# A change to a kernel

A Trainium2 kernel in raw Bass. Each change is traced through the code before it is run; then its result is given, and at the end why.

## The inputs

From the reference program:

~~~python
D_MODEL = 1024
BATCH = 1
SEQ = 256
DEPTH = 2
DEC_BATCH = 8
DEC_SEQ = 1
PAST_LEN = 1024
PAGE_SIZE = 128
N_MIXERS = 2
N_CONV_LAYERS = (DEPTH + 1) // 2
N_ATTN_LAYERS = DEPTH // 2
PLE_DIM = 256
EPS = 1e-6
D_CONV = D_MODEL
CONV_WIDTH = 31
N_HEADS = 16
QK_NOPE_DIM = 64
QK_ROPE_DIM = 32
V_HEAD_DIM = 64
Q_LORA = 384
KV_LORA = 256
ROPE_THETA = 10000.0
ATTN_SCALE = 1.0 / math.sqrt(QK_NOPE_DIM + QK_ROPE_DIM)
Q_BLOCK = 128
N_GROUPS = 4
EXPERTS_PER_GROUP = 8
N_EXPERTS = N_GROUPS * EXPERTS_PER_GROUP
TOP_K = 2
D_EXPERT = 256
kernel_name = "hybrid_conv_mla_hmoe_decode_step"
~~~

The reference program's inputs, by name, type and shape:

~~~text
x_prompt: float32 [1, 256, 1024]
x_sample: float32 [8, 1, 1024]
p_prompt: float32 [2, 1, 256, 256]
p_sample: float32 [2, 8, 1, 256]
state_conv: float32 [1, 8, 30, 1024]
cache_ckv: float32 [80, 1, 128, 256]
cache_kpe: float32 [80, 1, 128, 32]
page_table: int32 [8, 8]
norm_mix: float32 [2, 1024]
norm_ffn: float32 [2, 1024]
norm_final: float32 [1024]
conv_w_pw1: float32 [1, 1024, 2048]
conv_b_pw1: float32 [1, 2048]
conv_w_dw: float32 [1, 31, 1024]
conv_b_dw: float32 [1, 1024]
conv_ln_g: float32 [1, 1024]
conv_ln_b: float32 [1, 1024]
conv_w_pw2: float32 [1, 1024, 1024]
mla_w_dq: float32 [1, 1024, 384]
mla_g_q: float32 [1, 384]
mla_w_uq: float32 [1, 384, 1536]
mla_w_dkv: float32 [1, 1024, 288]
mla_g_kv: float32 [1, 256]
mla_w_uk: float32 [1, 256, 16, 64]
mla_w_uv: float32 [1, 256, 16, 64]
mla_w_o: float32 [1, 1024, 1024]
moe_w_group: float32 [2, 1024, 4]
moe_b_group: float32 [2, 4]
moe_w_expert: float32 [2, 1024, 32]
moe_b_expert: float32 [2, 32]
moe_w_gate: float32 [2, 32, 1024, 256]
moe_w_up: float32 [2, 32, 1024, 256]
moe_w_down: float32 [2, 32, 256, 1024]
ple_w_in: float32 [2, 256, 1024]
ple_g: float32 [2, 1024]
ple_w_gate: float32 [2, 1024, 1024]
~~~

## The kernel

This version passes the check below. Parts that the changes do not touch are left out, as marked.

~~~python
from contextlib import ExitStack
import numpy as np
import concourse.bass as bass
from concourse import mybir
F32 = mybir.dt.float32
I32 = mybir.dt.int32
U32 = mybir.dt.uint32
ALU = mybir.AluOpType
ACT = mybir.ActivationFunctionType
AX = mybir.AxisListType
P = 128
D = 1024
KD = D // P
TP, TS = 256, 8
T = TP + TS
TILES = [(0, 128), (128, 128), (256, TS)]
EPS = 1e-6
CW = 31
E, G, EG = 32, 4, 8
F = 256
FK = F // P
U = 32
NSTAT = 5
NSING = E - 2
NPR = NSING // 2 + 2
NGR = (NPR + 1) // 2
NSLOTS = 2 * U * NPR
FAR = 8192.0
NWIN = 2 * T // U
PLE = 256
H, DN, DR, DV = 16, 64, 32, 64
QL, KL = 384, 256
KQ, KK = QL // P, KL // P
PAGES, PAGE = 8, 128
PAST = PAGES * PAGE
SB = 4
# ... lines 37 to 43 left out
C_ID, C_ONE, C_TRI, C_ROT, C_COS, C_SIN = 0, 128, 256, 384, 512, 512 + T
# ... lines 45 to 62 left out
UW = 288
SW = (TQ - 1) * NQ + TP
PAIRS = KD // 2
SAMPLE_AT = [3, 5, 7, 9]
HK = DN + DR
# ... lines 68 to 76 stand in the diff
def pair_of(e):
    return e // 2 if e < NSING else e - NSING + NSING // 2
# ... lines 79 to 88 left out
G_PG1 = G_MOE1 + NMOE
NPIECE = G_PG1 + 4
# ... lines 91 to 96 stand in the diff
for _name, _c in [("n0", 8), ("ln", 8), ("n1", 8), ("n2", 8), ("n3", 8), ("q", KQ), ("kv", KK), ("n4", 8), ("n5", 8),
                  ("n6", 8)]:
    NORMS.append(_name if _name != 'ln' else 'lnv')
    SQ[_name] = _n
# ... lines 101 to 130 left out
def build(nc, a, out):
    NPOOL = a["cache_ckv"].shape[0]
    with ExitStack() as ctx:
        def sb(name, shape, dt=F32):
            return ctx.enter_context(nc.sbuf_tensor(name, shape, dt))
        def sem(name):
            return ctx.enter_context(nc.semaphore(name))
        ring = sb("ring", [P, NSLOT, SLOT])
        cst = sb("cst", [P, C_ALL])
        hT = sb("hT", [P, KD, T])
        xn_sq = sb("xn_sq", [P, 2, KD, T])
        xnT, sq = xn_sq[:, 0], xn_sq[:, 1]
# ... lines 143 to 148 left out
        rstd = sb("rstd", [P, T])
        pages = sb("pages", [1, TS * PAGES], I32)
        arena = sb("arena", [P, ARENA])
        bank = [ctx.enter_context(nc.psum_tensor(f"bank{i}", [P, 512], F32)) for i in range(8)]
        def place(at, *shape):
            n = int(np.prod(shape))
            v = arena[:, at:at + n]
            if len(shape) == 2:
                v = v.rearrange("p (a b) -> p a b", a=shape[0])
            elif len(shape) == 3:
                v = v.rearrange("p (a b c) -> p a b c", a=shape[0], b=shape[1])
            return v, at + n
        uT, q = place(0, KD, UW)
# ... lines 162 to 167 stand in the diff
        shifted = []
        for _ in range(2):
# ... lines 170 to 172 left out
        XR, q = place(0, 3, D)
        S, q = place(q, 2, 3, P)
        xe, q = place(q, 2, KD, P)
# ... lines 176 to 183 stand in the diff
        gtmp, q = place(q, T)
# ... lines 185 to 211 left out
        windows = sb("windows", [P, NWIN])
# ... lines 213 to 218 stand in the diff
        oT, q = place(q, KD, T)
        wukT = oT.rearrange("p a b -> p (a b)")[:, 0:KD * KL].rearrange("p (a b) -> p a b", a=KD)
# ... lines 221 to 262 left out
        ones = cst[:, C_ONE:C_ONE + P]
# ... lines 264 to 271 left out
        s_uk = sem("in_ukT")
# ... lines 273 to 278 stand in the diff
        s_dve = sem("dve_steps")
        s_pl = sem("pool_steps")
        s_zc = sem("centred_chunks")
        s_zn = sem("normed_chunks")
# ... lines 283 to 288 stand in the diff
        s_hot = sem("pair_masks")
# ... lines 290 to 300 left out
        s_tr = sem("hidden_turned")
# ... lines 302 to 308 left out
        s_ple = sem("h_embedded")
        s_gb = sem("gates_done")
        x_ids, x_w, x_code, x_diag, x_bc, x_S, x_ga, x_xe, x_gu, x_sg, x_hid, x_tr, x_ht, x_dn, x_out, x_gate, x_cb, x_add, \
            x_next = ([sem(f"x{i}_{n}") for i in range(2)] for n in
# ... lines 313 to 325 left out
        def open_bank(pe, key):
            b = turn[0] % 8
            turn[0] += 1
            taken[key] = (b, used[b])
            if used[b]:
                pe.wait_ge(free[b], used[b])
            used[b] += 1
            return bank[b]
        def is_full(key):
            return full[taken[key][0]]
        def arrive(eng, key):
            b, u = taken[key]
            eng.wait_ge(full[b], u + 1)
            return bank[b]
        def is_free(key):
            return free[taken[key][0]]
        def freed(eng, key):
            b, u = taken[key]
            eng.wait_ge(free[b], u + 1)
        def slot(g):
            return ring[:, g % NSLOT, :]
        def landed(eng, g):
            eng.wait_ge(w_in[g % NSLOT], arrivals(g))
# ... lines 349 to 357 left out
        def expert_landed(eng, l, e, c):
            if e in (3, 4):
                eng.wait_ge(s_aside[e, c], 16 * (l + 1))
            else:
                landed(eng, G_MOE[l] + RING_AT[e, c])
        def cols_of(j):
# ... lines 364 to 370 stand in the diff
                arrive(eng, ("taps", 2 * (p - 2) + 1))
            for b in blocks:
                for r in range(NQ):
                    eng.dma_start(shifted[p % 2][CG * r:CG * (r + 1), b],
                                  uT[CG * b:CG * (b + 1), 2 * p:2 * p + 2, r:r + SW]).then_inc(s_u4[p % 2], 16)
        block = ctx.enter_context(nc.Block())
        mm = nc.tensor.matmul
        tr = nc.tensor.transpose
        @block.tensor
        def _(pe):
            pe.wait_ge(s_cst, 16)
            def sum_squares(key, src, n, base):
                ps = open_bank(pe, key)
                for k in range(n):
# ... lines 385 to 390 stand in the diff
                    if wait:
# ... lines 392 to 398 stand in the diff
                    w = slot(g).rearrange("p (k f) -> p k f", k=KD)
                    landed(pe, g)
                    def wait(k):
                        if c == 0 and kind == 0:
# ... lines 403 to 408 stand in the diff
                    ps = open_bank(pe, ("taps", c))
# ... lines 410 to 414 left out
                    t.then_inc(is_full(("taps", c)), 1)
# ... lines 416 to 429 left out
            means(range(KD // 2, KD)).then_inc(is_full("lnm"), 1)
            sum_squares("lnv", sq, KD, SQ["ln"])
            for m in range(KD):
                g = G_PW2 + m // 2
                w = slot(g).rearrange("p (k f) -> p k f", k=KD)
# ... lines 435 to 441 stand in the diff
                for i, (t0, n) in enumerate(TILES):
                    for k in range(KD):
                        if i == 0:
                            pe.wait_ge(s_xn, KD * norm + k + 1)
                        t = mm(ps[0:n, i * (G + E):(i + 1) * (G + E)], xnT[:, k, t0:t0 + n], wr[:, l, k, :],
                               start=(k == 0), stop=(k == KD - 1))
                t.then_inc(is_full(("router", l)), 1)
                ps = open_bank(pe, ("inv", l))
                pe.wait_ge(s_inv, NORMS.index("n1" if l == 0 else "n4") + 1)
                for i, (t0, n) in enumerate(TILES):
                    t = mm(ps[0:n, i:i + 1], rstd[0:1, t0:t0 + n], ones[0:1, 0:1], start=True, stop=True)
                t.then_inc(is_full(("inv", l)), 1)
                for i, (t0, n) in enumerate(TILES):
                    for hf in range(2):
# ... lines 456 to 458 left out
                        t.then_inc(is_full(("row", l, i, hf)), 1)
# ... lines 460 to 498 left out
                def gate_up(q):
                    es, r = experts_of(q), q % 2
                    for h in range(2):
                        pe.wait_ge(s_xe[h], gb + q // 2 + 1)
                    if q >= 2:
                        pe.wait_ge(s_ht, pb + q - 1)
                    for e in sorted(set(es)):
                        for c in range(2):
                            expert_landed(pe, l, e, c)
                    w = [expert_gu(l, e) for e in es]
                    for k in range(KD):
                        for i in range(2):
                            x = xe[:, q // 2 % 2, k, 64 * r + U * i:64 * r + U * (i + 1)]
                            for c in range(2):
                                p0 = U * (2 * i + c)
                                t = mm(bank[2 + r][p0:p0 + U, 0:F].rearrange("p (c f) -> p c f", c=2), x,
                                       w[i][:, :, k * F + c * P:k * F + (c + 1) * P], start=(k == 0),
                                       stop=(k == KD - 1))
                    t.then_inc(s_gu, 1)
                def turn_hid(q):
                    pe.wait_ge(s_hid, pb + q + 1)
                    tr(bank[2 + q % 2][:, F:F + P], hid[:, q % 2, :], ident).then_inc(s_tr, 1)
# ... lines 521 to 538 left out
                def combine(j):
# ... lines 540 to 542 left out
                    at = KD * (gb + j)
                    for k in range(KD):
                        if k < 4 and j:
                            pe.wait_ge(s_add, at)
                        if k >= 4:
                            pe.wait_ge(s_add, at + k - 3)
# ... lines 549 to 551 left out
                for j in range(NGR - 1):
# ... lines 553 to 556 left out
                    else:
                        for i, key in enumerate(("slot1", "slot2", "gate1", "gate2")):
# ... lines 559 to 563 left out
                            t.then_inc(is_full((key, l)), 1)
                    turn_hid(a)
                    down(a)
# ... lines 567 to 573 stand in the diff
                    pe.wait_ge(s_add, KD * (gb + NGR - 1))
                    for i in range(2):
# ... lines 576 to 579 left out
                    with pe.Fori(0, NWIN) as w:
# ... lines 581 to 593 left out
                        for c in range(2):
                            t = mm(bank[3][:, c * U:(c + 1) * U], hid[0:U, c, :], ident[0:U, 0:U], start=True, stop=True)
                        t.then_inc(x_tr[l], 1)
                        pe.wait_ge(x_ht[l], w + 1)
# ... lines 598 to 604 stand in the diff
                        pe.wait_ge(x_gate[l], w + 1)
                        for k in range(KD):
                            if k >= 2:
# ... lines 608 to 629 stand in the diff
                return slot(G_DQ + k // 4)[:, 0:4 * QL].rearrange("p (k f) -> p k f", k=4)[:, k % 4, :]
# ... lines 631 to 641 stand in the diff
            chunk("krot", 1, lambda k: cst[:, C_ROT:C_ROT + P], lambda k: kr)
            uq = [slot(G_UQ + k) for k in range(KQ)]
            for k in range(KQ):
                landed(pe, G_UQ + k)
            for c in range(4):
                chunk(("qp", c), KQ, lambda k: uq[k][:, H * DN + c * P:H * DN + (c + 1) * P], lambda k: cqT[:, k, :],
                      wait=(lambda k: pe.wait_ge(s_cq, k + 1)) if c == 0 else None)
# ... lines 649 to 657 left out
            def keys(c):
                chunk(("kn", c), KK, lambda k: uk[:, k, c * P:(c + 1) * P], lambda k: ckvT[:, k, 0:TP], cols=TP,
                      wait=(lambda k: pe.wait_ge(s_ck, k + 1)) if c == 0 else None)
# ... lines 661 to 797 left out
            t.then_inc(is_full("so"), 1)
# ... lines 799 to 801 left out
            for m in range(KD):
                g = G_WO + m // 2
# ... lines 804 to 814 stand in the diff
        @block.vector
        def _(dve):
# ... lines 817 to 821 left out
            def inverse_root(key, n):
                ps = arrive(dve, key)
                v.tensor_scalar(rstd[:], ps[:, 0:T], 1.0 / n, EPS, ALU.mult, ALU.add).then_inc(is_free(key), 1)
                dve.wait_ge(s_rs, NORMS.index(key) + 1)
                v.reciprocal(rstd[:], rstd[:]).then_inc(s_inv, 1)
                dve.wait_ge(s_inv, NORMS.index(key) + 1)
            def norm(key, gain, col):
                inverse_root(key, D)
                for k in range(KD):
                    v.scalar_tensor_tensor(out=xnT[:, k, :], in0=hT[:, k, :], scalar=vcol(gain, col + k), in1=rstd[:],
                                           op0=ALU.mult, op1=ALU.mult).then_inc(s_xn, 1)
            def gained(gain, col, k):
                v.tensor_scalar(xnT[:, k, :], hT[:, k, :], vcol(gain, col + k), None, ALU.mult).then_inc(s_xn, 1)
# ... lines 835 to 850 stand in the diff
            dve.wait_ge(s_zero, 2)
            tap = wdw[:].rearrange("p (j k) -> p k j", k=KD)
# ... lines 853 to 864 stand in the diff
                step(v.reduce_sum(zT[:, c, TP:T], ctmp, AX.X))
                v.tensor_scalar(zT[:, c, TP:T], zT[:, c, TP:T], vcol("conv_b_dw", c), None, ALU.add)
            def prompt_taps(c):
                ps = arrive(dve, ("taps", c))
                v.tensor_scalar(zT[:, c, 0:TP], ps[:, 0:TP], vcol("conv_b_dw", c), None, ALU.add)\
                 .then_inc(is_free(("taps", c)), 1)
            for p in range(PAIRS):
# ... lines 872 to 878 stand in the diff
                    prompt_taps(2 * p - 1)
# ... lines 880 to 882 left out
            v.tensor_scalar(mu, ps[:, 0:T], 1.0 / D, None, ALU.mult).then_inc(is_free("lnm"), 1)
# ... lines 884 to 887 left out
                v.tensor_tensor(zT[:, k, :], zT[:, k, :], mu, ALU.subtract).then_inc(s_zc, 1)
# ... lines 889 to 895 stand in the diff
                    rt[n] for n in ("L", "gl8", "gmx", "em", "G32", "emx", "M1", "M2", "M", "pos", "ex", "eidx", "gidx",
                                    "gsum", "den", "w", "slots", "ge"))
                iota = cst[:, C_IOTA:C_IOTA + E]
                n3 = G + E
# ... lines 900 to 905 left out
                v.tensor_copy(rcol[0:TS, 2:3], inv[0:TS, 2:3]).then_inc(is_free(("inv", l)), 1)
# ... lines 907 to 911 left out
                t.then_inc(is_free(key), 1)
# ... lines 913 to 1003 left out
            def moe(l):
# ... lines 1005 to 1013 left out
                def hidden(q):
                    dve.wait_ge(s_sg, pb + q + 1)
                    if q >= 2:
                        dve.wait_ge(s_tr, pb + q - 1)
                    v.tensor_tensor(hid[:, q % 2, :], sg[:, q % 2, :], bank[2 + q % 2][:, P:2 * P], ALU.mult)\
                     .then_inc(s_hid, 1)
# ... lines 1020 to 1028 left out
                def add(j, k):
                    dve.wait_ge(s_cb, KD * (gb + j) + k + 1)
                    v.tensor_tensor(hT[:, k, :], hT[:, k, :], bank[CBANK[k % 4]][:, 0:T], ALU.add).then_inc(s_add, 1)
                window_in(0)
                for j in range(NGR - 1):
# ... lines 1034 to 1038 left out
                    hidden(b)
                    window_in(j + 1)
# ... lines 1041 to 1052 stand in the diff
                    if k:
                        dve.wait_ge(s_add, KD * (gb + NGR - 1) + k)
                        gained("ple_g", KD * l, k - 1)
            def general(l):
# ... lines 1057 to 1060 left out
                def coded(ins):
                    made[0] += 1
# ... lines 1063 to 1068 stand in the diff
                coded(v.reduce_sum(cnt[:], by_expert, AX.X))
                coded(v.tensor_tensor_scan(swap[:], ones[:, 0:E], cnt[:], 0.0, ALU.mult, ALU.add))
# ... lines 1071 to 1098 left out
                with dve.Fori(0, NWIN) as w:
# ... lines 1100 to 1115 left out
                    v.tensor_copy(xe[:, 1, :, 0:U], bank[0][:, 0:KD * U].rearrange("p (k n) -> p k n", k=KD))\
                     .then_inc(x_xe[l], 1)
                    dve.wait_ge(x_sg[l], w + 1)
# ... lines 1119 to 1125 stand in the diff
                         .then_inc(x_add[l], 1)
                    v.tensor_scalar(code[:], code[:], -float(U), None, ALU.add)
# ... lines 1128 to 1151 stand in the diff
                v.tensor_tensor(cqr[:, m, :], ps[:, 0:T], rstd[:], ALU.mult).then_inc(is_free(("cq", m)), 1)
            for m in range(KK):
                ps = arrive(dve, ("kv", m))
                v.tensor_tensor(kvr[:, m, :], ps[:, 0:T], rstd[:], ALU.mult).then_inc(is_free(("kv", m)), 1)
            ps = arrive(dve, "kpe")
            v.tensor_tensor(kr, ps[:, 0:T], rstd[:], ALU.mult).then_inc(is_free("kpe"), 1)
# ... lines 1158 to 1265 left out
            def sample_latent(B):
# ... lines 1267 to 1270 left out
                t.then_inc(is_free(("st", B)), 1)
# ... lines 1272 to 1291 left out
            sample_latent(1)
# ... lines 1293 to 1299 stand in the diff
            inverse_root("n5", D)
# ... lines 1301 to 1303 left out
        def _(act):
# ... lines 1305 to 1309 left out
            act.dma_start(stT, a["stateT"]).then_inc(s_st, 16)
# ... lines 1311 to 1313 left out
            def squares(name, src, n, ready, at=0):
                for k in range(n):
                    ready(k)
                    s.activation(sq[:, at + k, :], src[:, k, :], ACT.Square).then_inc(s_sq, 1)
            def root(key):
                freed(act, key)
                s.activation(rstd[:], rstd[:], ACT.Sqrt).then_inc(s_rs, 1)
            def h_ready(key):
                return lambda k: freed(act, key + (k,))
            squares("n0", hT, KD, lambda k: act.wait_ge(s_x, 16))
# ... lines 1324 to 1326 left out
                shift_blocks(act, p, range(NQ // 2, NQ))
# ... lines 1328 to 1339 stand in the diff
            for k in range(KD):
                act.wait_ge(s_zn, k + 1)
                s.activation(zT[:, k, :], zT[:, k, :], ACT.Silu, bias=vcol("conv_ln_b", k),
                             scale=vcol("conv_ln_g", k)).then_inc(s_zs, 1)
            squares("n1", hT, KD, h_ready(("pw2",)))
            root("n1")
            def moe(l):
                ex = rt["ex"]
                for i, (t0, n) in enumerate(TILES):
                    for hf in range(2):
# ... lines 1350 to 1356 left out
                        s.mul(XR[0:n, i, :].rearrange("t (k p) -> t p k", k=KD)[:, 64 * hf:64 * hf + 64, :],
                              ps[0:n, :].rearrange("t (p k) -> t p k", k=KD), rcol[0:n, i:i + 1])\
                         .then_inc(is_free(key), 1)
# ... lines 1360 to 1373 left out
                def silu(q):
                    act.wait_ge(s_gu, pb + q + 1)
                    if q >= 2:
                        act.wait_ge(s_hid, pb + q - 1)
                    s.activation(sg[:, q % 2, :], bank[2 + q % 2][:, 0:P], ACT.Silu).then_inc(s_sg, 1)
                def hidden_T(q):
                    act.wait_ge(s_tr, pb + q + 1)
                    if q >= 2:
                        act.wait_ge(s_dn, pb + q - 1)
                    s.copy(hidT[:, q % 2, :], bank[2 + q % 2][:, F:F + P]).then_inc(s_ht, 1)
# ... lines 1384 to 1403 left out
                for x, key in enumerate(("slot1", "slot2", "gate1", "gate2")):
                    ps = arrive(act, (key, l))
                    s.copy((slotsT if x < 2 else gatesT)[:, x % 2, :], ps[:, 0:T]).then_inc(is_free((key, l)), 1)
                for j in range(NGR - 1):
# ... lines 1408 to 1410 left out
                    hidden_T(a)
                    pair_out(a)
# ... lines 1413 to 1419 stand in the diff
                        act.wait_ge(x_gu[l], w + 1)
                        s.activation(sg[0:U], bank[1][0:U, 0:F].rearrange("p (c f) -> p c f", c=2), ACT.Silu)\
                         .then_inc(x_sg[l], 1)
                        act.wait_ge(x_dn[l], w + 1)
# ... lines 1424 to 1431 stand in the diff
                root("n2" if l == 0 else "n5")
            def pin_in(l, m):
                key = ("pin", l, m)
# ... lines 1435 to 1447 stand in the diff
            root("q")
            root("kv")
            for c in range(4):
                ps = arrive(act, ("qp", c))
                s.copy(qpr[:, c, :], ps[:, 0:T]).then_inc(is_free(("qp", c)), 1)
            for m in range(KD):
# ... lines 1454 to 1456 left out
                s.copy(qsT[:, m, :], ps[:, TP:T]).then_inc(is_free(("qn", m)), 1)
            def keys_in(c):
# ... lines 1459 to 1461 left out
                t.then_inc(is_free(("kn", c)), 1)
            keys_in(0)
            keys_in(1)
            for i in range(2):
                for hf in range(2):
                    ps = arrive(act, ("V", i, hf))
                    s.copy(V[:, i, hf * 512:(hf + 1) * 512], ps[:, :]).then_inc(is_free(("V", i, hf)), 1)
            ps = arrive(act, "ckr")
            s.copy(ckR[0:TS, :], ps[0:TS, 0:KL]).then_inc(is_free("ckr"), 1)
# ... lines 1471 to 1488 left out
            def sample_exp(B):
# ... lines 1490 to 1493 left out
                for q2 in range(3):
                    n = 512 if q2 < 2 else 1
                    ps = bank[taken[("ss", B, q2)][0]]
                    s.activation(pp[:, 512 * q2:512 * q2 + n], ps[:, 0:n], ACT.Exp, bias=sstat[:, B, 3:4], scale=SCALE,
                                 accum_out=sstat[:, B, 4 + q2:5 + q2]).then_inc(is_free(("ss", B, q2)), 1)
# ... lines 1499 to 1511 left out
            squares("n4", hT, KD, h_ready(("wo",)))
            root("n4")
# ... lines 1514 to 1520 stand in the diff
            if c < 2:
# ... lines 1522 to 1524 left out
        def _(pool):
            g = nc.gpsimd
            pool.dma_start(pages[:], a["page_table"]).then_inc(s_pg, 16)
            g.memset(uT[:, :, 0:CW - 1], 0.0).then_inc(s_zero, 1)
            g.memset(uT[:, :, CW - 1 + TP:UW], 0.0).then_inc(s_zero, 1)
# ... lines 1530 to 1534 left out
            pool.wait_ge(s_xn, KD)
            eye = cst[:, C_EYE:C_EYE + CG].unsqueeze(1).to_broadcast([P, NQ * TQ, CG])
# ... lines 1537 to 1543 stand in the diff
            made = [0]
            def step(ins):
# ... lines 1546 to 1548 left out
            def moe(l):
# ... lines 1550 to 1553 left out
                with pool.If(pool.value_load(mostI[0:1, 0:1], min_val=0, max_val=NSLOTS) > 0):
                    pool.wait_ge(s_dn, NPR * (l + 1) - 1)
# ... lines 1556 to 1563 left out
            def load_kpe(B):
                for i in range(SB):
                    with pool.Fori(0, PAGES) as n:
                        pg = pool.value_load(pages[0:1, bass.ds(n + (SB * B + i) * PAGES, 1)], min_val=0,
# ... lines 1568 to 1590 left out
        def _(sp):
# ... lines 1592 to 1619 left out
            def fill(g):
                used_up(g)
                at = g - (NMOE if g > G_MOE0 else 0) - (NMOE if g > G_MOE1 else 0)
# ... lines 1623 to 1690 left out
def packed(x):
# ... lines 1692 to 1720 left out
        for kind in range(2):
# ... lines 1722 to 1727 left out
    dkv = x["mla_w_dkv"][0]
    dkv = np.concatenate([dkv[:, 0:KL]] + [dkv[:, KL:]] * (P // DR), 1)
# ... lines 1730 to 1760 left out
~~~

## The check

Each version is built for the chip and then run in the instruction-level simulator with its race detector on. The run must end, and the outputs must be finite and agree with the reference within bounds. A version can fail by a data race, a semaphore race, a deadlock, NaN or inf, wrong values, a read of memory that it has not written, or a refusal by the build. The simulator fills memory that was never written with NaN and refuses most reads of bytes that still belong to an earlier tile.

## Change 1, to the kernel above

~~~diff
--- before.py
+++ after.py
@@ -68,9 +68,8 @@
 def both(e):
     return [(e, 0), (e, 1), (e + 1, 0), (e + 1, 1), (e, 2), (e + 1, 2)]
 MOE_PIECES = both(0) + [(e, c) for e in (2, NSTAT) for c in range(3)]
-for _e in range(NSTAT + 1, NSING, 2):
+for _e in range(NSTAT + 1, E, 2):
     MOE_PIECES += both(_e)
-MOE_PIECES += [(e, c) for e in (E - 2, E - 1) for c in range(3)]
 NMOE = len(MOE_PIECES)
 RING_AT = {piece: i for i, piece in enumerate(MOE_PIECES)}
 ASIDE = [(3, 0), (3, 1), (3, 2), (4, 2), (4, 0), (4, 1)]
@@ -91,6 +90,7 @@
 G_PIN, G_MOE, G_PG = [G_PIN0, G_PIN1], [G_MOE0, G_MOE1], [G_PG0, G_PG1]
 def arrivals(g):
     return 16 * (g // NSLOT + 1)
+SUMMED = ["n1", "n3", "n4", "n6"]
 NORMS = []
 SQ = {}
 _n = 0
@@ -162,6 +162,7 @@
         zT, q = place(q, KD, T)
         stT, q = place(q, KD, TS, CW)
         sgu, q = place(q, 4, T)
+        uraw, q = place(q, 2, T)
         ctmp, q = place(q, TS, CW)
         mu, q = place(q, T)
         dg, q = place(q, KD, NQ * TQ, CG)
@@ -176,8 +177,8 @@
         sg, q = place(q, 2, P)
         hid, q = place(q, 2, P)
         hidT, q = place(q, 2, P)
-        by_expert, _ = place(q - 4 * P, E, 8)
-        by_window, _ = place(q - 4 * P, NWIN, E)
+        by_expert, _ = place(q - 6 * P, E, 8)
+        by_window, _ = place(q - 6 * P, NWIN, E)
         diag, _ = place(q, 4, 3 * P)
         O, q = place(q, 2, D)
         gate, q = place(q, 2, T)
@@ -213,6 +214,7 @@
         windowsI = sb("windowsI", [P, NWIN], I32)
         sgp, q = place(0, 2, T)
         tgp, q = place(q, 2, T)
+        xaT, q = place(q, KD, T)
         Q, q = place(0, H, TP)
         qsT, q = place(q, KD + 3, TS)
         qpeS, q = place(q, 4, TS)
@@ -273,6 +275,7 @@
         s_aside = {piece: sem(f"aside{piece[0]}_{piece[1]}") for piece in ASIDE}
         s_sq = sem("squares")
         s_xn = sem("xn_chunks")
+        s_acc = sem("squares_added")
         s_rs = sem("roots")
         s_inv = sem("inverse_roots")
         s_col = sem("inverse_roots_turned")
@@ -283,6 +286,8 @@
         s_zs = sem("silu_chunks")
         s_zero = sem("pads_zeroed")
         s_dg = sem("tap_diagonals")
+        s_sgu = sem("gating_sigmoids")
+        s_glu = sem("gated_chunks")
         s_u4 = [sem(f"shifted{i}") for i in range(2)]
         s_ex = sem("router_exp")
         s_pre = sem("router_diffs")
@@ -364,7 +369,7 @@
             return min(P, NSLOTS - P * j)
         CBANK = (6, 7, 0, 1)
         def shift_blocks(eng, p, blocks):
-            freed(eng, ("pw1", 0, 2 * p + 1))
+            eng.wait_ge(s_glu, 2 * p + 2)
             if p == 0:
                 eng.wait_ge(s_zero, 2)
             if p >= 2:
@@ -385,6 +390,12 @@
                     pe.wait_ge(s_sq, base + k + 1)
                     t = mm(ps[:, 0:T], ones, src[:, k, :], start=(k == 0), stop=(k == n - 1))
                 t.then_inc(is_full(key), 1)
+            def last_sum(key):
+                ps = open_bank(pe, key)
+                pe.wait_ge(s_acc, (KD - 2) * (SUMMED.index(key) + 1))
+                mm(ps[:, 0:T], ones, sq[:, 0, :], start=True, stop=False)
+                pe.wait_ge(s_sq, SQ[key] + KD)
+                mm(ps[:, 0:T], ones, sq[:, KD - 1, :], start=False, stop=True).then_inc(is_full(key), 1)
             def chunk(key, n, lhs, rhs, cols=T, wait=None):
                 ps = open_bank(pe, key)
                 for k in range(n):
@@ -392,7 +403,6 @@
                         wait(k)
                     t = mm(ps[:, 0:cols], lhs(k), rhs(k), start=(k == 0), stop=(k == n - 1))
                 t.then_inc(is_full(key), 1)
-            sum_squares("n0", sq, KD, SQ["n0"])
             def expand(c):
                 for kind in range(2):
                     g = G_PW1 + 2 * (c // 2) + kind
@@ -403,6 +413,8 @@
                             pe.wait_ge(s_xn, k + 1)
                     chunk(("pw1", kind, c), KD, lambda k: w[:, k, (c % 2) * P:(c % 2 + 1) * P],
                           lambda k: xnT[:, k, :], wait=wait)
+                    if c == 0 and kind == 0:
+                        sum_squares("n0", sq, KD, SQ["n0"])
             def taps(p):
                 pe.wait_ge(s_u4[p % 2], 16 * NQ * NQ * (p // 2 + 1))
                 for c in (2 * p, 2 * p + 1):
@@ -435,7 +447,7 @@
                 landed(pe, g)
                 chunk(("pw2", m), KD, lambda k: w[:, k, (m % 2) * P:(m % 2 + 1) * P], lambda k: zT[:, k, :],
                       wait=(lambda k: pe.wait_ge(s_zs, k + 1)) if m == 0 else None)
-            sum_squares("n1", sq, KD, SQ["n1"])
+            last_sum("n1")
             def moe(l, norm):
                 ps = open_bank(pe, ("router", l))
                 pe.wait_ge(s_wr, 32)
@@ -567,7 +579,10 @@
                     gate_up(b)
                     gather(j + 1)
                     turn_hid(b)
+                    if j == NGR - 2:
+                        gate_up(NPR - 1)
                     down(b)
+                turn_hid(NPR - 1)
                 combine(NGR - 2)
                 pe.wait_ge(s_perm, l + 1)
                 with pe.If(pe.value_load(mostI[0:1, 0:1], min_val=0, max_val=NSLOTS) > 0):
@@ -598,7 +613,7 @@
                         wd = aside[:, 2, :].rearrange("p (k f) -> p k f", k=FK)
                         for h in range(2):
                             for c in range(2):
-                                t = mm(bank[4 + h][0:U, :], hidT[:, 0, c * U:(c + 1) * U],
+                                t = mm(bank[4 + h][0:U, :], hidT[:, 1, c * U:(c + 1) * U],
                                        wd[:, c, h * 512:(h + 1) * 512], start=(c == 0), stop=(c == 1))
                         t.then_inc(x_dn[l], 1)
                         pe.wait_ge(x_out[l], w + 1)
@@ -608,22 +623,32 @@
                                 pe.wait_ge(x_add[l], KD * w + (k - 1))
                             mm(bank[6 + k % 2][:, 0:T], O[0:U, 1, k * P:(k + 1) * P], gate[0:U, 1, :], start=True,
                                stop=True).then_inc(x_cb[l], 1)
-                gate_up(NPR - 1)
-                turn_hid(NPR - 1)
+                    pe.wait_ge(x_add[l], KD * NWIN)
                 down(NPR - 1)
                 combine(NGR - 1)
                 turn[0] += (2 - turn[0]) % 8
             def embed(l, norm):
-                for m in range(KD):
+                key = "n2" if l == 0 else "n5"
+                sums = open_bank(pe, key)
+                first = open_bank(pe, ("pg", l, 0))
+                landed(pe, G_PG[l])
+                for k in range(KD):
+                    pe.wait_ge(s_xn, KD * norm + k + 1)
+                    t = mm(first[:, 0:T], slot(G_PG[l]).rearrange("p (k f) -> p k f", k=KD)[:, k, 0:P], xnT[:, k, :],
+                           start=(k == 0), stop=(k == KD - 1))
+                    if k == KD - 1:
+                        t.then_inc(is_full(("pg", l, 0)), 1)
+                    pe.wait_ge(s_sq, SQ[key] + k + 1)
+                    t = mm(sums[:, 0:T], ones, sq[:, k, :], start=(k == 0), stop=(k == KD - 1))
+                t.then_inc(is_full(key), 1)
+                for m in range(1, KD):
                     g = G_PG[l] + m // 2
                     w = slot(g).rearrange("p (k f) -> p k f", k=KD)
                     landed(pe, g)
-                    chunk(("pg", l, m), KD, lambda k: w[:, k, (m % 2) * P:(m % 2 + 1) * P], lambda k: xnT[:, k, :],
-                          wait=(lambda k: pe.wait_ge(s_xn, KD * norm + k + 1)) if m == 0 else None)
+                    chunk(("pg", l, m), KD, lambda k: w[:, k, (m % 2) * P:(m % 2 + 1) * P], lambda k: xnT[:, k, :])
             moe(0, 1)
-            sum_squares("n2", sq, KD, SQ["n2"])
             embed(0, 2)
-            sum_squares("n3", sq, KD, SQ["n3"])
+            last_sum("n3")
             def dkv(k):
                 return slot(G_DKV + k // 4)[:, 0:4 * (KL + P)].rearrange("p (k f) -> p k f", k=4)[:, k % 4, :]
             def dq(k):
@@ -631,11 +656,11 @@
             for g in (G_DQ, G_DQ + 1, G_DKV, G_DKV + 1):
                 landed(pe, g)
             for m in range(KQ):
-                chunk(("cq", m), KD, lambda k: dq(k)[:, m * P:(m + 1) * P], lambda k: xnT[:, k, :],
+                chunk(("cq", m), KD, lambda k: dq(k)[:, m * P:(m + 1) * P], lambda k: xaT[:, k, :],
                       wait=(lambda k: pe.wait_ge(s_xn, KD * 3 + k + 1)) if m == 0 else None)
             for m in range(KK):
-                chunk(("kv", m), KD, lambda k: dkv(k)[:, m * P:(m + 1) * P], lambda k: xnT[:, k, :])
-            chunk("kpe", KD, lambda k: dkv(k)[:, KL:KL + P], lambda k: xnT[:, k, :])
+                chunk(("kv", m), KD, lambda k: dkv(k)[:, m * P:(m + 1) * P], lambda k: xaT[:, k, :])
+            chunk("kpe", KD, lambda k: dkv(k)[:, KL:KL + P], lambda k: xaT[:, k, :])
             sum_squares("q", sq, KQ, SQ["q"])
             sum_squares("kv", sq[:, KQ:KQ + KK, :], KK, SQ["kv"])
             freed(pe, "kpe")
@@ -804,11 +829,10 @@
                 w = slot(g).rearrange("p (k f) -> p k f", k=KD)
                 landed(pe, g)
                 chunk(("wo", m), KD, lambda k: w[:, k, (m % 2) * P:(m % 2 + 1) * P], lambda k: oT[:, k, :])
-            sum_squares("n4", sq, KD, SQ["n4"])
+            last_sum("n4")
             moe(1, 4)
-            sum_squares("n5", sq, KD, SQ["n5"])
             embed(1, 5)
-            sum_squares("n6", sq, KD, SQ["n6"])
+            last_sum("n6")
         v, s = nc.vector, nc.scalar
         def vcol(name, k):
             return vt[:, VCOL[name] + k:VCOL[name] + k + 1]
@@ -835,16 +859,26 @@
             def add_to_h(key, k):
                 ps = arrive(dve, key)
                 v.tensor_tensor(hT[:, k, :], hT[:, k, :], ps[:, 0:T], ALU.add).then_inc(is_free(key), 1)
-            def add_and_gain(group, gain, col):
+            def add_square(key, k):
+                at = (KD - 2) * SUMMED.index(key)
+                dve.wait_ge(s_sq, SQ[key] + k + 1)
+                if k > 1:
+                    dve.wait_ge(s_acc, at + k - 1)
+                v.tensor_tensor(sq[:, 0, :], sq[:, 0, :], sq[:, k, :], ALU.add).then_inc(s_acc, 1)
+            def add_and_gain(group, gain, col, key):
                 for k in range(KD + 1):
                     if k < KD:
                         add_to_h(group + (k,), k)
                     if k:
                         freed(dve, group + (k - 1,))
                         gained(gain, col, k - 1)
+                    if k >= 3:
+                        add_square(key, k - 2)
             dve.wait_ge(s_x, 16)
             dve.wait_ge(s_vec, 16)
-            norm("n0", "norm_mix", 0)
+            for k in range(KD):
+                gained("norm_mix", 0, k)
+            inverse_root("n0", D)
             dve.wait_ge(s_dw, 16)
             dve.wait_ge(s_tab, 16)
             dve.wait_ge(s_st, 16)
@@ -853,12 +887,20 @@
             def glu(c):
                 key = ("pw1", 0, c)
                 ps = arrive(dve, key)
-                freed(dve, ("pw1", 1, c))
-                v.scalar_tensor_tensor(out=uT[:, c, CW - 1:CW - 1 + TP], in0=ps[:, 0:TP], scalar=vcol("conv_b_pw1", c),
-                                       in1=sgu[:, c % 4, 0:TP], op0=ALU.add, op1=ALU.mult)
-                v.scalar_tensor_tensor(out=stT[:, c, :, CW - 1], in0=ps[:, TP:T], scalar=vcol("conv_b_pw1", c),
-                                       in1=sgu[:, c % 4, TP:T], op0=ALU.add, op1=ALU.mult)\
-                 .then_inc(is_free(key), 1)
+                if c >= 2:
+                    dve.wait_ge(s_glu, c - 1)
+                v.tensor_tensor(uraw[:, c % 2, :], ps[:, 0:T], rstd[:], ALU.mult).then_inc(is_free(key), 1)
+                key = ("pw1", 1, c)
+                ps = arrive(dve, key)
+                if c >= 4:
+                    dve.wait_ge(s_glu, c - 3)
+                v.tensor_tensor(sgu[:, c % 4, :], ps[:, 0:T], rstd[:], ALU.mult).then_inc(is_free(key), 1)
+                dve.wait_ge(s_sgu, c + 1)
+                v.scalar_tensor_tensor(out=uT[:, c, CW - 1:CW - 1 + TP], in0=uraw[:, c % 2, 0:TP],
+                                       scalar=vcol("conv_b_pw1", c), in1=sgu[:, c % 4, 0:TP], op0=ALU.add, op1=ALU.mult)
+                v.scalar_tensor_tensor(out=stT[:, c, :, CW - 1], in0=uraw[:, c % 2, TP:T],
+                                       scalar=vcol("conv_b_pw1", c), in1=sgu[:, c % 4, TP:T], op0=ALU.add,
+                                       op1=ALU.mult).then_inc(s_glu, 1)
             def sample_taps(c):
                 step(v.tensor_tensor(ctmp, stT[:, c, :, :], tap[:, c, :].unsqueeze(1).to_broadcast([P, TS, CW]),
                                      ALU.mult))
@@ -872,7 +914,7 @@
                 for c in (2 * p, 2 * p + 1):
                     glu(c)
                 for c in (2 * p, 2 * p + 1):
-                    freed(dve, ("pw1", 0, c))
+                    dve.wait_ge(s_glu, c + 1)
                     sample_taps(c)
                 if p:
                     prompt_taps(2 * p - 2)
@@ -889,7 +931,7 @@
             inverse_root("lnv", D)
             for k in range(KD):
                 v.tensor_tensor(zT[:, k, :], zT[:, k, :], rstd[:], ALU.mult).then_inc(s_zn, 1)
-            add_and_gain(("pw2",), "norm_ffn", 0)
+            add_and_gain(("pw2",), "norm_ffn", 0, "n1")
             inverse_root("n1", D)
             def route(l):
                 L, gl8, gmx, em, G32, emx, M1, M2, M, pos, ex, eidx, gidx, gsum, den, w, slots, ge = (
@@ -1041,12 +1083,12 @@
                     group_gates(j)
                     if j + 2 < NGR:
                         select(l, j + 2)
+                hidden(NPR - 1)
                 group_gates(NGR - 1)
                 for k in range(KD):
                     add(NGR - 2, k)
                 with dve.If(dve.value_load(mostI[0:1, 0:1], min_val=0, max_val=NSLOTS) > 0):
                     general(l)
-                hidden(NPR - 1)
                 for k in range(KD + 1):
                     if k < KD:
                         add(NGR - 1, k)
@@ -1063,6 +1105,7 @@
                     ins.then_inc(x_code[l], 1)
                     dve.wait_ge(x_code[l], made[0])
                 dve.wait_ge(s_cb, KD * NGR * (l + 1) - KD)
+                dve.wait_ge(s_tr, NPR * (l + 1))
                 coded(v.tensor_scalar(late8[:], cst[:, C_IOTA:C_IOTA + 8], float(U), float(U), ALU.mult, ALU.add))
                 coded(v.tensor_tensor(by_expert, late[:].unsqueeze(2).to_broadcast([P, E, 8]),
                                       late8[:].unsqueeze(1).to_broadcast([P, E, 8]), ALU.is_gt))
@@ -1119,7 +1162,7 @@
                     v.tensor_tensor(hid[0:U], sg[0:U], bank[1][0:U, F:2 * F].rearrange("p (c f) -> p c f", c=2),
                                     ALU.mult).then_inc(x_hid[l], 1)
                     dve.wait_ge(x_tr[l], w + 1)
-                    v.tensor_copy(hidT[:, 0, 0:2 * U], bank[3][:, 0:2 * U]).then_inc(x_ht[l], 1)
+                    v.tensor_copy(hidT[:, 1, 0:2 * U], bank[3][:, 0:2 * U]).then_inc(x_ht[l], 1)
                     for k in range(KD):
                         dve.wait_ge(x_cb[l], KD * w + (k + 1))
                         v.tensor_tensor(hT[:, k, :], hT[:, k, :], bank[6 + k % 2][:, 0:T], ALU.add)\
@@ -1128,24 +1171,29 @@
                     v.tensor_scalar(slotsT, slotsT, -float(U), None, ALU.add).then_inc(x_next[l], 1)
                     dve.wait_ge(x_next[l], 3 * w + 3)
             def embed(l):
+                name = "n3" if l == 0 else "n6"
                 for m in range(KD + 1):
                     if m < KD:
                         key = ("pg", l, m)
                         ps = arrive(dve, key)
                         v.tensor_tensor(sgp[:, m % 2, :], ps[:, 0:T], rstd[:], ALU.mult).then_inc(is_free(key), 1)
-                    if m:
+                    if 1 <= m <= KD:
                         dve.wait_ge(s_gb, KD * l + m)
                         step(v.tensor_tensor(tgp[:, (m - 1) % 2, :], sgp[:, (m - 1) % 2, :], pinT[:, m - 1, :],
                                              ALU.mult))
                         v.tensor_tensor(hT[:, m - 1, :], hT[:, m - 1, :], tgp[:, (m - 1) % 2, :], ALU.add)\
                          .then_inc(s_ple, 1)
+                        if l == 0:
+                            dve.wait_ge(s_ple, m)
+                            v.tensor_scalar(xaT[:, m - 1, :], hT[:, m - 1, :], vcol("norm_mix", KD + m - 1), None,
+                                            ALU.mult).then_inc(s_xn, 1)
+                    if 3 <= m <= KD:
+                        add_square(name, m - 2)
                 dve.wait_ge(s_ple, KD * (l + 1))
             dve.wait_ge(s_done, 32)
             moe(0)
             inverse_root("n2", D)
             embed(0)
-            for k in range(KD):
-                gained("norm_mix", KD, k)
             inverse_root("n3", D)
             for m in range(KQ):
                 ps = arrive(dve, ("cq", m))
@@ -1293,7 +1341,7 @@
             ps = arrive(dve, "so")
             v.tensor_copy(oT[:, :, TP:T], ps[:, 0:KD * TS].rearrange("p (c b) -> p c b", c=KD))\
              .then_inc(is_free("so"), 1)
-            add_and_gain(("wo",), "norm_ffn", KD)
+            add_and_gain(("wo",), "norm_ffn", KD, "n4")
             inverse_root("n4", D)
             dve.wait_ge(s_done, 32 + 64)
             moe(1)
@@ -1328,12 +1376,9 @@
             for c in range(KD):
                 if c and c % 2 == 0:
                     shift(c // 2 - 1)
-                key = ("pw1", 1, c)
-                ps = arrive(act, key)
-                if c >= 4:
-                    freed(act, ("pw1", 0, c - 4))
-                s.activation(sgu[:, c % 4, :], ps[:, 0:T], ACT.Sigmoid, bias=vcol("conv_b_pw1", KD + c))\
-                 .then_inc(is_free(key), 1)
+                freed(act, ("pw1", 1, c))
+                s.activation(sgu[:, c % 4, :], sgu[:, c % 4, :], ACT.Sigmoid, bias=vcol("conv_b_pw1", KD + c))\
+                 .then_inc(s_sgu, 1)
             shift(PAIRS - 1)
             squares("ln", zT, KD, lambda k: act.wait_ge(s_zc, k + 1))
             root("lnv")
@@ -1413,7 +1458,10 @@
                     silu(b)
                     window_in(j + 1)
                     hidden_T(b)
+                    if j == NGR - 2:
+                        silu(NPR - 1)
                     pair_out(b)
+                hidden_T(NPR - 1)
                 act.wait_ge(s_perm, l + 1)
                 with act.If(act.value_load(mostI[0:1, 0:1], min_val=0, max_val=NSLOTS) > 0):
                     with act.Fori(0, NWIN) as w:
@@ -1424,8 +1472,6 @@
                         for h in range(2):
                             t = s.copy(O[0:U, 1, 512 * h:512 * (h + 1)], bank[4 + h][0:U, :])
                         t.then_inc(x_out[l], 1)
-                silu(NPR - 1)
-                hidden_T(NPR - 1)
                 pair_out(NPR - 1)
                 squares("n2" if l == 0 else "n5", hT, KD,
                         lambda k: act.wait_ge(s_add, KD * (gb + NGR - 1) + k + 1))
@@ -1435,13 +1481,16 @@
                 ps = arrive(act, key)
                 s.copy(pinT[:, m, :], ps[:, 0:T]).then_inc(is_free(key), 1)
             def embed(l):
-                for m in range(KD):
-                    freed(act, ("pg", l, m))
-                    s.activation(sgp[:, m % 2, :], sgp[:, m % 2, :], ACT.Sigmoid).then_inc(s_gb, 1)
+                for m in range(KD + 1):
+                    if m < KD:
+                        freed(act, ("pg", l, m))
+                        s.activation(sgp[:, m % 2, :], sgp[:, m % 2, :], ACT.Sigmoid).then_inc(s_gb, 1)
+                    if m:
+                        act.wait_ge(s_ple, KD * l + m)
+                        s.activation(sq[:, m - 1, :], hT[:, m - 1, :], ACT.Square).then_inc(s_sq, 1)
             act.wait_ge(s_done, 32)
             moe(0)
             embed(0)
-            squares("n3", hT, KD, lambda k: act.wait_ge(s_ple, k + 1))
             root("n3")
             squares("q", cqr, KQ, lambda k: freed(act, ("cq", k)))
             squares("kv", kvr, KK, lambda k: freed(act, ("kv", k)), at=KQ)
@@ -1514,7 +1563,6 @@
             act.wait_ge(s_done, 32 + 64)
             moe(1)
             embed(1)
-            squares("n6", hT, KD, lambda k: act.wait_ge(s_ple, KD + k + 1))
             root("n6")
         def expert_weights(l, e, c):
             w = a[("moe_w_gate", "moe_w_up", "moe_w_down")[c]][l][bass.ds(e, 1)]
@@ -1537,7 +1585,7 @@
             for c in range(KD):
                 g.tensor_tensor(dg[:, c], wq[:, c * NQ * TQ:(c + 1) * NQ * TQ].unsqueeze(2)
                                 .to_broadcast([P, NQ * TQ, CG]), eye, ALU.mult).then_inc(s_dg, 1)
-            freed(pool, ("pw1", 0, KD - 1))
+            pool.wait_ge(s_glu, KD)
             arrive(pool, ("taps", KD - 2))
             pool.dma_start(out["csp"], uT[:, :, TP:TP + CW - 1]).then_inc(s_done, 16)
             pool.dma_start(out["css"], stT).then_inc(s_done, 16)
~~~

### Trace

1. The diff, in order.
 - `MOE_PIECES`: the last pair goes through `both`, giving interleaved pieces.
 - `SUMMED`, `s_acc`, `last_sum`, `add_square`: the squares are summed on Vector into `sq[:, 0, :]`.
 - `uraw` is added in the convolution arena; `by_expert`/`by_window` start at `q - 6 * P`; `xaT` is added in the attention arena.
 - `s_sgu`, `s_glu`: the gating is rebuilt, with n0's root applied after pw1.
 - The last pair's `gate_up`, `turn_hid`, `silu`, `hidden`, `hidden_T` move ahead of the `If`; in the general path `hidT` row 0 becomes row 1.
 - `embed`: n2/n5 sums interleave with pg chunk 0; squares for n3/n6 move into the loop; for l == 0, `xaT` is written there.

2. Pieces. `NSING = 30`. The old loop runs 6, 8, ..., 28, then six pieces for 30 and 31. The new loop adds `both(30)`, also six, so `NMOE` is unchanged. `RING_AT` is keyed by piece. For the order of use, the last `gate_up` needs (30,0), (30,1), (31,0), (31,1), and `down` needs (30,2), (31,2), which suits the new order. Fills presumably walk `MOE_PIECES` (the lines are left out).

3. n0. Vector's `gained` writes `xnT` with s_xn 1..8, the same count as before. PE runs pw1 kind 0 c 0, then `sum_squares("n0")`, then kind 1. Does Vector block PE? `inverse_root` arrives at n0, which needs s_sq 1..8 from Scalar after s_x only. Chunk 0's weights come from sp. No cycle.

4. Bank order. Previously n0 took bank 0, pw1(0,0) bank 1 and pw1(1,0) bank 2. Now pw1(0,0) takes bank 0 and n0 bank 1. `open_bank` counts uses per bank, and `free`/`full` follow. The total of turns is equal, and `is_free("n0")` is released by `inverse_root`. Fine.

5. `glu(c)`. `uraw[c % 2]` is written after s_glu ≥ c-1, so glu(c-2) has ended. `sgu[c % 4]` is written after s_glu ≥ c-3, so glu(c-4) has ended. Scalar's sigmoid waits on `freed(("pw1", 1, c))`, so the raw write has landed, and increments s_sgu. Vector's s_sgu ≥ c+1 covers it. `uraw` is written and then read on Vector: is that read-after-write covered? The wait s_sgu ≥ c+1 follows free of pw1(1,c), incremented by the second tensor_tensor, which comes after the uraw write in the in-order Vector queue. The Trainium skill's VectorE page says that one intervening op removes the stale read, and Vector is strict FIFO. Whether the race detector treats completion of the later instruction as covering the earlier one is seen in existing code: the old `glu` wrote uT with no increment and only the second op incremented, with `shift_blocks` on other queues relying on it. The new code needs the same property.

6. Does the rstd read hold? `inverse_root` ends with a wait on s_inv. Is `rstd` rewritten while glu reads it? The next writer is `inverse_root("lnv")` on the same queue, behind Vector's waits s_glu ≥ c+1, which cover those reads. Scalar's root("lnv") waits for that write. Fine.

7. Scalar's order: `shift(c // 2 - 1)` at c = 2 waits s_glu ≥ 2, needing s_sgu ≥ 2, which Scalar gave at c = 0, 1. At p = 2 (c = 6) it arrives at taps 1, needing s_u4[0], of which shift(0) supplied Scalar's half. Vector's glu(6) waits for s_sgu ≥ 7, issued after shift(2), which waits s_glu ≥ 6 and taps 1. PE's order of expand and taps is hidden, but both the old and new Vector waited on the same Scalar output. PE's kind-0 pw1 banks are now freed before Vector waits for kind 1, and the kind-1 banks by Vector's second tensor_tensor instead of Scalar's sigmoid. No new cycle shows.

8. The stT output column: `sample_taps` waits s_glu ≥ c+1. The Pool output DMAs wait s_glu ≥ 8, where they formerly waited on free of the last pw1. For p = 0, s_glu ≥ 2 covers uT. Good. `ctmp` and the later arena shift by 2·264 = 528 words. `ARENA` is left out; `dg` ends the convolution layout near `shifted`. How `ARENA` is computed is not printed, so no total can be formed.

9. n1 in `add_and_gain`: k runs 0..8; at k = 3..8, `add_square(key, 1..6)`. This gives 6 = KD-2 increments. The sum covers sq0 + sq1..sq6, with sq7 left to PE: `last_sum` takes sq[0] and sq[7] after s_acc ≥ 6·(i+1). Complete. `add_square(k=1)` waits s_sq ≥ SQ+2, so sq0 is written; k > 1 waits s_acc ≥ at + k-1. For index 1, at = 6 and k = 2 waits for 7, correct.

10. Does Scalar's square of chunk k deadlock with it? `h_ready` waits free pw2 k. At Vector's k = 3, `add_square(1)` needs square 1, which needs pw2 1, done. But Scalar must reach squares n1 after all Silus, which PE's pw2 also needs. No cycle.

11. WAR on sq. Squares n1 rewrite sq[0] after sum lnv read it: Scalar passed root("lnv"), which followed PE's full. For squares n2 after n1, similar. For n3 inside `embed`, Scalar writes `sq[:, m-1]` after s_ple. PE's n2 sums read sq; Vector's `inverse_root("n2")` arrives at n2's full before its embed, and s_ple follows. Ordered. Squares q after n3: `root("n3")` waits freed n3, after PE read. Vector's reads of sq1..6 precede. Ordered.

12. `embed` on PE. `sums = open_bank` for n2, `first` for pg 0. pg 0's last matmul increments full at k = 7, then n2's follows. Two open groups are in different banks. Old order was n2, then pg 0: same bank assignment. The `turn` alignment leaves banks 2 and 3 for them, both used earlier by the moe directly. Bank 2 holds what?

13. The moe uses `bank[2 + r]` for gate_up, with q even in bank 2. NPR = 30//2 + 2 = 17, so the last q is 16, r = 0, bank 2. NGR = 9. After moe, turn%8 = 2, so n2 takes bank 2. Last access there: `hidden_T(16)` on Scalar, bank 2 columns F:F+P. PE's down(16) waits on hidT (s_ht, left out), so it is ordered. pg 0 takes bank 3, last read by hidden_T(15), with s_ht in order on Scalar. But the general path uses bank 3 too, read by Vector's x_ht; PE waits on it. Fine.

14. The moved `gate_up(16)`. In j = NGR-2 = 7, a, b = 14, 15 (combination lines hidden). After turn_hid(15), gate_up(16) waits s_ht ≥ pb+15, i.e. hidden_T(14), read of bank 2 done. It waits s_xe[h] ≥ gb + 8 + 1 = 9: xe window 8, which `gather(8)` supplies just before, on PE. Who copies the window? `window_in(8)` on Vector and on Scalar at j = 7: Scalar issues `silu(b)`, `window_in(8)`, `hidden_T(15)`, then `silu(16)`. Vector issues hidden(15), window_in(8), group_gates(7), hidden(16). All precede. It then writes bank 2 columns 0:256; silu(14) and hidden(14) read them, both before hidden_T(14). Good.

15. Then down(15) on PE waits s_ht for hidden_T(15), which Scalar issues before silu(16). pair_out(15) after silu(16), which needs s_gu from gate_up(16), issued by PE before down(15). Does gate_up(16) need something that pair_out(15) gives? s_xe and s_ht only, plus weights (30,*) in the ring. Ring refill `used_up` is hidden: slots for (30,0..1),(31,0..1) need release of older pieces. If `NSLOT` is small and down(15) pieces (28,2),(29,2) hold slots, gate pieces sit in the next four; these must be resident together with two down pieces. In the steady state, gate_up(b) already runs before down of an earlier pair? There, `down(a)` precedes `gate_up(b)`. Now the gate pieces of gate_up(16) must be in the ring before down(15). `NSLOT` and `used_up` are left out, so this cannot be closed fully; (29,2) and (31,1) are five positions apart, and (28,2) to (31,1) span 6.

16. PE: `turn_hid(16)` after down(15) waits s_hid ≥ 17. Vector's hidden(16) waits s_sg ≥ 17 and s_tr ≥ pb+15. Before it, Vector does `group_gates(7)` and `select` none at j = 7; hidden(16) needs nothing from combine(7). But what do Vector's adds at j = 7 need? add(6,k) sits in hidden lines in the loop; PE's combine(6) sits in its loop before. Same order as before.

17. `hidden_T(16)` on Scalar writes `hidT[:, 0]`, and waits s_dn ≥ pb+15 for down(14). pair_out(15) precedes it in order. It sits before the `If`, so the general path must leave `hidT[:, 0]` alone: it uses row 1, whose last reader is down(15). Vector writes row 1 after x_tr, which PE raises inside its general section, behind down(15) on PE. Matched at both writer and reader.

18. Other buffers used after the `If`: `down(16)` reads hidT row 0 and writes bank 4, and combine(8) reads O and gate. The general section uses `sg[0:U]`, `hid[0:U]` (both rows), xe row 1, banks 0, 1, 3, 4 to 7. sg/hid of q = 16 are consumed: Vector waits s_tr ≥ 17·(l+1) in `general`; window 8 uses xe row 0, general uses row 1. `by_expert` needs 256 words, `by_window` 16.5→16 windows ·32 = 512 words (NWIN = 528/32 = 16). Base: q is after hidT, so q - 768 is sg start; sg 256, hid 256, hidT 256: 512 words cover sg+hid exactly, stopping at hidT. Old base q-512 would have covered hid and hidT; the shift protects hidT row 0.

19. Is sg safe? by_expert is written after s_tr ≥ 17, after hidden(16) read sg. Good. `diag` after q overlaps O; does it need waiting? Unchanged. O row 1: pair_out(15) and combine. O's group 8 (pair 16) is row 0; general writes O row 1, after combine(7), as before. Pool's `s_dn ≥ NPR(l+1)-1` is down(15), still before the `If`.

20. PE's new `x_add ≥ KD * NWIN` = 128 inside the `If` follows the Fori, 8·16 increments. It orders banks 6/7. down(16) writes banks presumably 4/5, read by Scalar before x_out. Good.

21. `xaT` sits at 2·2·264 = 1056 words, pushing Q and others by 2112. It is written during embed(0), where sgp/tgp live at 0. Which moe data lives at 1056..3168? XR is 3·1024 = 3072 words, S up to 3840. Their readers are the gathers and, in the general path, the matmuls inside the `If`; no pending reader by embed. The pinT buffer is placed in hidden lines; if it were in the arena it must avoid this region, not visible. Reads of xaT on PE wait s_xn ≥ 24 + k+1: previous s_xn increments are n0 8, n1 8, n2 8, then 8 in embed. Correct. Previously xnT for n3 overwrote after pg reads; no such WAR now.

22. s_xn on `embed(1, 5)` waits 8·5+: n4 index 4, n5 index 5. Consistent. Moved square: Scalar reads hT after s_ple m; no later writer before n3. Vector's `add_square(name, m-2)` at m = 3..8 gives 6. At m = 3 it needs square 1, which Scalar issues after m = 2, following sgp activation of m = 2, freed already. At m = 8, add_square(6) needs square index 6, Scalar's loop m = 7: it first waits freed pg 7, given by Vector at m = 7. Good. Square 7 needs s_ple 8, no deadlock.

23. Pool: where do other users of the attention arena, such as its cache loads, land? Arena positions chain by q, so late buffers move 2112 words higher. `shifted`, the convolution tail, and cache latents filled early are hidden. The arena budget cannot be formed. `wukT` sits on `oT`, loaded by DMA with `s_uk`; its gate is not printed, though its place moves by 2112 words relative to the moe layout, which may matter if it is loaded early.

24. Weighing. Semaphore values, banks, and hidT/sg/hid lifetimes show no fault on the printed lines. The riskiest new access is hidT row 0 held across the general path, closed by row 1 and `q - 6 * P`; the next is the ring residency of step 15 and the early-loaded arena buffers of step 23, whose lines are left out. The forecast is that the version passes.

Verdict before the run: it passes the check (chance of passing: 71 in 100).

### Result

The version passed the check. It also gave the right result on a Trainium2 chip.

## Why change 1 passed

A near version failed with a data race:

~~~text
RaceCondition: Single-core race (core 0)
WRITE(xn_sq) without proper synchronization with prior op READ(xn_sq) which is PE instruction #1580, but this WRITE is only synchronized with PE instructions through #1571.
Prior Instruction I-2254 :  PE Matmult wait:S[bank_free6]>=7 out=[dt.float32@bank6_set:[[512, 128], [1, 264]]] in=[dt.float32@xn_sq_set:[[4224, 128], [1, 264]], dt.float32@ring_set+10368:[[18432, 128], [1, 128]]] start_tensor_calc=True stop_tensor_calc=False tile_size=(128, 128) tile_position=(0, 0) 
[cut]
~~~

From that version to this one (the hunks that bear on the fault; 21 others are left out):

~~~diff
--- before.py
+++ after.py
@@ -215,4 +215,5 @@
         sgp, q = place(0, 2, T)
         tgp, q = place(q, 2, T)
+        xaT, q = place(q, KD, T)
         Q, q = place(0, H, TP)
         qsT, q = place(q, KD + 3, TS)
@@ -651,9 +657,9 @@
                 landed(pe, g)
             for m in range(KQ):
-                chunk(("cq", m), KD, lambda k: dq(k)[:, m * P:(m + 1) * P], lambda k: xnT[:, k, :],
+                chunk(("cq", m), KD, lambda k: dq(k)[:, m * P:(m + 1) * P], lambda k: xaT[:, k, :],
                       wait=(lambda k: pe.wait_ge(s_xn, KD * 3 + k + 1)) if m == 0 else None)
             for m in range(KK):
-                chunk(("kv", m), KD, lambda k: dkv(k)[:, m * P:(m + 1) * P], lambda k: xnT[:, k, :])
-            chunk("kpe", KD, lambda k: dkv(k)[:, KL:KL + P], lambda k: xnT[:, k, :])
+                chunk(("kv", m), KD, lambda k: dkv(k)[:, m * P:(m + 1) * P], lambda k: xaT[:, k, :])
+            chunk("kpe", KD, lambda k: dkv(k)[:, KL:KL + P], lambda k: xaT[:, k, :])
             sum_squares("q", sq, KQ, SQ["q"])
             sum_squares("kv", sq[:, KQ:KQ + KK, :], KK, SQ["kv"])
@@ -1169,5 +1186,6 @@
                         if l == 0:
                             dve.wait_ge(s_ple, m)
-                            gained("norm_mix", KD, m - 1)
+                            v.tensor_scalar(xaT[:, m - 1, :], hT[:, m - 1, :], vcol("norm_mix", KD + m - 1), None,
+                                            ALU.mult).then_inc(s_xn, 1)
                     if 3 <= m <= KD:
                         add_square(name, m - 2)
~~~

The easiest place to break is the early production of the next layer's input inside `embed(0)`. At trip m Vector writes chunk m-1 once ("pg", 0, m) is full, while PE goes on reading all eight `xnT` chunks for every pg output up to m = 7. The passing version writes `xaT[:, m - 1, :]`, and the cq, kv and kpe chunks read `xaT`, gated by `s_xn, KD * 3 + k + 1`. So `xnT` is not overwritten under those matmuls.

The near version had `gained("norm_mix", KD, m - 1)` there, which writes `xnT`. Its message reports a WRITE of xn_sq ordered with PE only through #1571, against a read by #1580. That read starts at offset 0, chunk 0 of `xnT`. Its output is bank 6: n2 takes bank 2, pg 0 bank 3, so pg 3 takes bank 6, and its ring operand has the odd-m 128-column offset. Likely the write is trip m = 1 after pg 1, and the read is the first matmul of pg 3: eight matmuls of pg 2 lie between. The rule, from the message and code, is that a write must be ordered after every earlier read of the same bytes; fullness of pg 1 does not cover pg 2 to 7.

The trace in hindsight. The forecast was right. Step 21 touched the deciding point ("no such WAR now"), but step 24 ranked `hidT` as riskiest. False words:
- Step 21, "pushing Q and others by 2112": `Q, q = place(0, H, TP)` restarts at 0, so xaT (1056 to 3168) lies inside Q's 4096 words. Steps 23 and 24 inherit this: nothing after Q moves.
- Steps 2 and 15: by `pair_of`, expert 30 is pair 15 and 31 is pair 16, so down(15) likely needs (30,2), not "(28,2),(29,2)", and the last gate_up (31,0), (31,1).
- Step 15, "five positions apart": (29,2) to (31,1) is four; "span 6" holds only inclusively.

Ring refill, `ARENA` and Q's writers over xaT rest on left-out lines; the pass settles them for this run's inputs.

To carry over. When a chunk's production is moved into a loop whose matmuls still read the old tensor, check that the new chunks go to bytes no remaining matmul reads, and that every consumer was switched. For a placed buffer, check whether the next `place` chains or restarts at 0.
